# A change to a kernel

A Trainium2 kernel in Tile. Each change is traced through the code before it is run; then its result is given, and at the end why.

## The inputs

From the reference program:

~~~python
D_MODEL = 1024
BATCH = 1
SEQ = 1024
DEPTH = 4
N_MIXERS = 3
EPS = 1e-6
N_A = (DEPTH + 2) // 3
N_B = (DEPTH + 1) // 3
N_C = DEPTH // 3
HG_HEADS = 8
HG_DK = D_MODEL // HG_HEADS
HG_DV = D_MODEL // HG_HEADS
HG_CHUNK = 64
HG_IN = 4 * D_MODEL
SW_HEADS = 16
SW_KV_HEADS = 4
SW_GROUP = SW_HEADS // SW_KV_HEADS
SW_DH = 64
SW_WINDOW = 128
SW_BLOCK = 128
SW_QW = SW_HEADS * SW_DH
SW_KVW = SW_KV_HEADS * SW_DH
SW_IN = 2 * SW_QW + 2 * SW_KVW
ROPE_THETA = 10000.0
POS_OFFSET_MAX = 4096
GD_QK_HEADS = 8
GD_V_HEADS = 16
GD_DK = 128
GD_DV = 128
GD_CONV = 4
GD_CHUNK = 64
GD_QKW = GD_QK_HEADS * GD_DK
GD_VW = GD_V_HEADS * GD_DV
GD_QKV = 2 * GD_QKW + GD_VW
GD_IN = GD_QKV + GD_VW + 2 * GD_V_HEADS
kernel_name = 'hybrid_hgrn2_swa_sink_gdn_interleaved'
~~~

The reference program's inputs, by name, type and shape:

~~~text
x: float32 [1, 1024, 1024]
c: float32 [1, 1024]
positions: int32 [1, 1024]
hgrn_lb: float32 [4, 1024]
ada_w: float32 [4, 1024, 3072]
ada_b: float32 [4, 3072]
norm_g: float32 [4, 1024]
hg_in_w: float32 [2, 1024, 4096]
hg_out_w: float32 [2, 1024, 1024]
hg_onorm: float32 [2, 128]
sw_in_w: float32 [1, 1024, 2560]
sw_out_w: float32 [1, 1024, 1024]
sw_qnorm: float32 [1, 64]
sw_knorm: float32 [1, 64]
sw_sinks: float32 [1, 16]
gd_in_w: float32 [1, 1024, 6176]
gd_out_w: float32 [1, 2048, 1024]
gd_conv_w: float32 [1, 4, 4096]
gd_a_log: float32 [1, 16]
gd_dt_bias: float32 [1, 16]
gd_onorm: float32 [1, 128]
~~~

## The kernel

This version passes the check below. Parts that the changes do not touch are left out, as marked.

~~~python
import math
from contextlib import ExitStack
import numpy as np
import concourse.bass as bass
import concourse.tile as tile
from concourse import mybir
from concourse.masks import make_identity
from concourse._compat import with_exitstack
F32 = mybir.dt.float32
F32R = mybir.dt.float32r
BF16 = mybir.dt.bfloat16
I32 = mybir.dt.int32
# ... lines 13 to 17 left out
P = 128
T = 1024
D = 1024
KT = D // P
HT = 512
NC = HT // P
EPS = 1e-6
RSQRT_MAGIC = float(0x5F3759DF)
RAW, WB = 3, 4
NB = {"n_acc": 1, "n_sq": 2}
# ... lines 28 to 30 left out
PRH, PRS, PR = 150, 200, (150, 150)
# ... lines 32 to 37 left out
    for _ in g:
# ... lines 39 to 43 left out
    for _ in range(n):
# ... lines 45 to 61 left out
class Trunk:
    def __init__(self, ctx, tc, ins):
# ... lines 64 to 67 left out
        self.wp = pool("wp")
# ... lines 69 to 75 left out
        self.pd = self.dram.tile([D, T], F32, name="pd")
# ... lines 77 to 91 left out
    def open_norm(self):
        self.nst = ExitStack()
        self.np = self.nst.enter_context(self.tc.tile_pool(name="np", bufs=1, reuse_waits="tile", side="right"))
# ... lines 95 to 103 left out
    def tied(self, mms):
        with self.burst():
            first = mms[0]()
            with self.tc.issue_after(first.ins):
                for m in mms[1:]:
                    m()
    def psum(self, tag, name, bufs):
        return self.ps.tile([P, HT], F32, name=name, tag=tag, bufs=bufs)
# ... lines 112 to 114 left out
    def rsqrt(self, x, n, tag, pool=None):
        nc, pool = self.nc, pool or self.sm
        y = pool.tile([P, n], F32, name="rs_y", tag=tag + "y", bufs=2)
        t = pool.tile([P, n], F32, name="rs_t", tag=tag + "t", bufs=2)
        nc.vector.tensor_scalar(y.bitcast(I32), x.bitcast(I32), -0.5, RSQRT_MAGIC, ALU.mult, ALU.add)
        for _ in range(3):
            nc.vector.scalar_tensor_tensor(t, y, -0.5, x, ALU.mult, ALU.mult)
            nc.vector.tensor_tensor(t, t, y, ALU.mult)
            nc.vector.scalar_tensor_tensor(y, t, 1.5, y, ALU.add, ALU.mult)
        return y
    def load_w(self, src, scale=None):
        nc = self.nc
        shape = list(src.shape)
        raw = self.wp.tile([P, HT], F32, name="w_raw", tag="raw", bufs=RAW)
        hi = self.wp.tile([P, HT], F32R, name="w_hi", tag="whi", bufs=WB)
        lo = self.wp.tile([P, HT], F32R, name="w_lo", tag="wlo", bufs=WB)
        raw, hi, lo = (x[:, :math.prod(shape[1:])] for x in (raw, hi, lo))
        if len(shape) == 3:
            raw, hi, lo = (x.rearrange("p (a b) -> p a b", a=shape[1]) for x in (raw, hi, lo))
        with self.tc.high_priority(offset=self.pw):
            nc.sync.dma_start(raw, src)
            if scale is None:
                nc.scalar.copy(hi, raw)
                nc.vector.tensor_tensor(lo, raw, hi.bitcast(F32), ALU.subtract)
            else:
                nc.scalar.activation(hi, raw, AF.Copy, scale=scale)
                nc.vector.scalar_tensor_tensor(lo, raw, scale, hi.bitcast(F32), ALU.mult, ALU.subtract)
# ... lines 142 to 151 left out
    def mm3(self, out, a, b, start, stop):
        mm = self.nc.tensor.matmul
        mm(out, a[0], b[0], start=start, stop=False)
        mm(out, a[0], b[1], start=False, stop=False)
        mm(out, a[1], b[0], start=False, stop=stop)
    def setup(self, tmp):
        nc, const, ins = self.nc, self.const, self.ins
        self.ident = const.tile([P, P], F32, name="ident")
        make_identity(nc, self.ident)
# ... lines 161 to 163 left out
        rows = tmp.tile([96, P], F32, name="rows")
# ... lines 165 to 169 left out
        brows = tmp.tile([96, P], F32, name="brows")
        nc.sync.dma_start(brows, ins["ada_b"].rearrange("l (k p) -> (l k) p", p=P))
        self.par = const.tile([P, 96], F32, name="par")
        pt = self.psum("tr", "par_ps", 1)
        nc.tensor.transpose(pt[:, :75], rows[:75, :], self.ident[:75, :75])
        nc.tensor.transpose(pt[:, 128:224], brows, self.ident[:96, :96])
# ... lines 176 to 181 left out
        m = tmp.tile([P, 8], F32, name="lb_m")
        e = tmp.tile([P, 4, 8], F32, name="lb_e")
        s = tmp.tile([P, 8], F32, name="lb_s")
# ... lines 185 to 187 left out
        for l in range(4):
            nc.vector.tensor_tensor(e[:, l, :], lb[:, l, :], m, ALU.subtract)
# ... lines 190 to 200 left out
        nc.vector.tensor_tensor(self.lb, self.lb, e[:, 0, :], ALU.subtract)
        self.omlb = const.tile([P, 8], F32, name="omlb")
        nc.vector.tensor_scalar(self.omlb, self.lb, -1.0, 1.0, ALU.mult, ALU.add)
    def conv_taps(self, sp):
# ... lines 205 to 207 left out
        pt = self.psum("tr", "taps_ps", 1)
        nc.tensor.transpose(pt[:, :P], rows, self.ident)
        self.taps = self.const.tile([P, P], F32, name="taps")
        nc.vector.tensor_copy(self.taps, pt[:, :P])
    def level_masks(self):
# ... lines 213 to 217 left out
        lmask = const.tile([P, 7 * 64], U8, name="lmask")
        self.eye32 = const.tile([P, P], F32, name="eye32")
        nc.vector.tensor_tensor(a, ti, si, ALU.subtract)
        nc.vector.tensor_scalar(self.eye32, a, 0, None, ALU.is_equal)
        self.lmask, o = {}, 0
        for l, nb in ((0, 2), (1, 4), (3, 4)):
# ... lines 224 to 226 left out
            nc.vector.tensor_tensor(a, b, a, ALU.subtract)
            for n in range(1, nb):
                w = P * (nb - n) // nb
                m = lmask[:, o:o + w].rearrange("p (q b j) -> p q b j", b=nb - n, j=j)
                nc.vector.tensor_scalar(m, a.rearrange("p (q b j) -> p q b j", b=nb, j=j)[:, :, n:, :], n, None, ALU.is_equal)
                self.lmask[l, n] = m
                o += w
    def load_x(self, sp, hf):
        nc = self.nc
        x = self.ins["x"].rearrange("o t d -> (o t) d")
        self.open_x(hf)
        ssq = sp.tile([P, NC], F32, name=f"x_ssq{hf}")
        n = 0
        for c in range(NC):
            tt, ts = hf * NC + c, slice(c * P, (c + 1) * P)
            xt = sp.tile([P, D], F32, name="x_in", tag="x_in", bufs=3)
            nc.sync.dma_start(xt, x[tt * P:(tt + 1) * P, :])
            sq = sp.tile([P, D], F32, name="x_sq", tag="x_sq", bufs=1)
            nc.scalar.activation(sq, xt, AF.Square, accum_out=ssq[:, c:c + 1])
            for g in range(2):
                pt = self.proj_ps("x_ps")
                for k in range(4):
                    nc.tensor.transpose(pt[:, k * P:(k + 1) * P], xt[:, (4 * g + k) * P:(4 * g + k + 1) * P], self.ident)
                dst = self.x[hf][:, 4 * g:4 * g + 4, ts]
                src = pt.rearrange("p (k t) -> p k t", k=4)
                (nc.scalar.copy if n % 2 else nc.vector.tensor_copy)(dst, src)
                n += 1
        return ssq
    def store_x(self, out, hf):
        nc = self.nc
        o = out.rearrange("o t d -> (o t) d")
        with self.tc.tile_pool(name=f"out{hf}", bufs=1, reuse_waits="tile", side="right") as op:
# ... lines 259 to 265 stand in the diff
                    (nc.scalar.copy if c % 2 else nc.vector.tensor_copy)(xo, pt)
                    nc.sync.dma_start(o[t0:t0 + P, g * HT:(g + 1) * HT], xo)
    def rope_tables(self, sp):
        nc, ins = self.nc, self.ins
        tmp = lambda name: sp.tile([P, 8, 32], F32, name="rope_" + name)
        pi = sp.tile([8, P], I32, name="pos_i", tag="pos_i", bufs=1)
        pf = sp.tile([8, P], F32, name="pos_f", tag="pos_f", bufs=1)
        nc.sync.dma_start(pi, ins["positions"].rearrange("o (n p) -> (o n) p", p=P))
        nc.vector.tensor_copy(pf, pi)
        pt = self.psum("tr", "pos_ps", 1)
        nc.tensor.transpose(pt[:, :8], pf, self.ident[:8, :8])
        pos = sp.tile([P, 8], F32, name="pos", tag="pos", bufs=1)
        nc.vector.tensor_copy(pos, pt[:, :8])
        invf = sp.tile([P, 32], F32, name="invf", tag="invf", bufs=1)
        f = [np.float32(10000.0 ** (-n / 64)) for n in range(0, 64, 2)]
        for n in range(32):
            nc.gpsimd.memset(invf[:, n:n + 1], float(f[n]))
        ang = tmp("ang")
        nc.vector.tensor_tensor(ang, pos[:, :, None].to_broadcast([P, 8, 32]), invf[:, None, :].to_broadcast([P, 8, 32]), ALU.mult)
        n_ = tmp("rev")
        big = 12582912.0
        nc.vector.tensor_scalar(n_, ang, 1.0 / (2 * math.pi), big, ALU.mult, ALU.add)
        nc.vector.tensor_scalar(n_, n_, big, None, ALU.subtract)
        c1 = 6.28125
        c2 = float(np.float32(math.floor((2 * math.pi - c1) * 2 ** 20) / 2 ** 20))
# ... lines 291 to 294 left out
        cs = tmp("cs")
# ... lines 296 to 303 left out
        for nm, sc in (("sw_qnorm", 0.125), ("sw_knorm", 1.0)):
            g = sp.tile([P, 64], F32, name="g_" + nm, tag="g_" + nm, bufs=1)
            nc.sync.dma_start(g, ins[nm].to_broadcast([P, 64]))
# ... lines 307 to 311 left out
            for a in range(2):
                o = slice(a * 32, a * 32 + 32)
                gg = lambda b: gb[:, b:b + 1, :].to_broadcast([P, 8, 32])
# ... lines 315 to 317 left out
            self.rope.append(self.dram.tile([P, 1024], F32, name="rope_" + nm))
            nc.gpsimd.dma_start(self.rope[-1], cs_)
    def ada_first(self, i, sp, steps):
        nc = self.nc
        w = self.ins["ada_w"][i].rearrange("(k p) n -> p k n", p=P)
        for part, pe in steps:
# ... lines 324 to 327 left out
            if pe:
                pr = self.psum("lev", "ada_row", 2)
# ... lines 330 to 332 left out
                nc.scalar.copy(acc, pr[0:1, :])
# ... lines 334 to 343 left out
    def ada(self, i, parts):
# ... lines 345 to 348 left out
        for part in parts:
            acc = self.adap.tile([P, HT], F32, name="ada_acc", tag="acc", bufs=1)
            for k in range(KT):
                wt = self.wp.tile([P, HT], F32, name="ada_w", tag="raw", bufs=RAW)
# ... lines 353 to 355 left out
            at = self.wp.tile([P, HT], F32, name="ada_t", tag="raw", bufs=RAW)
            nc.vector.transpose(at, acc)
            nc.vector.tensor_reduce(red[:, part - p0, :], at.rearrange("p (j r) -> p j r", r=32), AX.X, ALU.add)
            if part == parts[-1]:
                pm = self.psum("tr", "ada_ps", 1)[:, :16 * (p1 - p0)]
                nc.tensor.matmul(pm, self.eye32, red.rearrange("p a j -> p (a j)"), start=True, stop=True)
                pv = pm.rearrange("p (a m) -> p a m", m=4)
                for m in range(4):
                    ms = slice(m * 32, (m + 1) * 32)
                    nc.vector.tensor_tensor(self.mod[ms, i, 4 * p0:4 * p1], pv[ms, :, m], self.adab[ms, i * 24 + 4 * p0:i * 24 + 4 * p1], ALU.add)
# ... lines 366 to 368 left out
    def ada_cols(self, i, part, acc):
        nc = self.nc
        pm = self.psum("tr", "ada_ps", 1)
# ... lines 372 to 382 left out
    def gate(self, i, k):
        return self.mod[:, i, 16 + k:17 + k]
    def norm_stats(self, hf, ssq=None):
        nc = self.nc
        x = self.x[hf]
        tmp = lambda name: self.np.tile([P, HT], F32, name=name, tag=name, bufs=NB[name])
        ms = self.sm.tile([P, NC], F32, name="n_ms", tag="n_ms", bufs=2)
        if ssq is None:
            acc = tmp("n_acc")
            for k in range(KT):
                if k == 0:
                    nc.scalar.activation(acc, x[:, k, :], AF.Square)
                else:
                    sq = tmp("n_sq")
                    nc.scalar.activation(sq, x[:, k, :], AF.Square)
                    nc.vector.tensor_tensor(acc, acc, sq, ALU.add)
            pc = self.psum("tr", "n_ps", 1)
            for c in range(NC):
                nc.tensor.matmul(pc[:, c:c + 1], acc[:, c * P:(c + 1) * P], self.ones[:, 0:1], start=True, stop=True)
            ssq = pc[:, 0:NC]
        nc.vector.tensor_scalar(ms, ssq, 1.0 / D, EPS, ALU.mult, ALU.add)
        r = self.rsqrt(ms, NC, "n")
        dg = tmp("n_sq").rearrange("p (c t) -> p c t", c=NC)
        nc.vector.tensor_tensor(dg, self.ident[:, None, :].to_broadcast([P, NC, P]), r[:, :, None].to_broadcast([P, NC, P]), ALU.mult)
# ... lines 407 to 409 left out
    def norm_apply(self, i, hf, rb):
# ... lines 411 to 414 left out
        for k in range(KT):
            t = self.psum("lev", "n_t", 2)
            G, S = self.gcol[:, i, k:k + 1], self.shift(i, k)
# ... lines 418 to 421 left out
    def proj_fm(self, w, c0, evac, halves=(0, 1)):
        w = self.pre.pop(c0, None) or self.load_cols(w, c0)
        for hf in halves:
# ... lines 425 to 434 left out
    def rest(self, i, w_out, ks, os, hf, scale=None):
        ws = [[self.load_w(w_out[k * P:(k + 1) * P, a * HT:(a + 1) * HT], scale) for a in range(2)] for k in ks]
        for j in range(KT):
            ps = self.proj_ps("out_ps")
            for n, (w, o) in enumerate(zip(ws, os)):
                a = [x[:, (j % 4) * P:(j % 4 + 1) * P] for x in w[j // 4]]
                self.mm3(ps, a, o, n == 0, n == len(ws) - 1)
                yield 650
            xj = self.x[hf][:, j, :]
            self.nc.vector.scalar_tensor_tensor(xj, ps, self.gate(i, j), xj, ALU.mult, ALU.add)
    def gdn(self, i, side):
# ... lines 446 to 448 left out
        gp = st.enter_context(self.tc.tile_pool(name="gdn", bufs=1, reuse_waits="tile"))
        U, H, C = 8, 16, 8
        bufs = GB
        def tl(tag, dt=F32):
            return gp.tile([P, HT], dt, name=f"gd_{tag}", tag=tag, bufs=bufs[tag])
# ... lines 454 to 456 left out
        raw = self.wp.tile([P, HT], F32, name="w_raw", tag="raw", bufs=RAW)[:, :KT * 32].rearrange("p (k n) -> p k n", k=KT)
# ... lines 458 to 466 left out
        def decays():
# ... lines 468 to 511 left out
            pd = self.psum("lev", "d_ps", 2)
# ... lines 513 to 559 left out
        def proj_kq(u, dd, halves=((0, 1),)):
            if not dd:
                dd.update(k=[0, 0], q=[0, 0], kt=[0, 0], v={})
                dd["ms"] = gp.tile([P, 2 * C], F32, name="gd_ms", tag="ms", bufs=2)
# ... lines 564 to 581 left out
            ms = dd["ms"]
# ... lines 583 to 606 left out
        def proj_z(u, dd, halves=(0, 1)):
# ... lines 608 to 614 left out
        def inverse(u, dd):
# ... lines 616 to 648 left out
            A = gp.tile([P, 1024], F32, name="gd_A", tag="blk", bufs=1)
# ... lines 650 to 694 left out
            self.tied([f for g in range(N) for f in (
# ... lines 696 to 698 left out
            nc.scalar.copy(Z[R[1], :, 0:32], za[R[1]])
# ... lines 700 to 703 left out
            self.tied([lambda g=g, q=q: nc.tensor.matmul(z[q, g % 8, :], uv[lo, g, up], Z[lo, g, :], start=True, stop=True)
# ... lines 705 to 707 left out
            nc.scalar.copy(Z[up, 0:8], z[up])
# ... lines 709 to 711 left out
            self.tied([lambda g=g, q=q: nc.tensor.matmul(z[q, g % 8, :], Z[up, g, :], uv[up, g, up], start=True, stop=True)
                       for n in range(8) for g, q in ((n + 8, up), (n, lo))])
            nc.scalar.copy(uv[lo, 0:8, up], z[lo])
            nc.vector.tensor_copy(uv[lo, 8:16, up], z[up])
            yield 900
        def finish(u, dd, hf, ot, ms):
# ... lines 718 to 721 left out
            nc.vector.scalar_tensor_tensor(ms, ms, 1.0 / P, s2[:, None, :].to_broadcast([P, 2, NC]), ALU.mult, ALU.mult)
            nc.vector.tensor_scalar(ms, ms, EPS, None, ALU.add)
            r = self.rsqrt(ms.rearrange("p a c -> p (a c)"), 2 * NC, "go", gp)
            nc.vector.scalar_tensor_tensor(f, r.rearrange("p (a c) -> p a c", a=2), 0.5, sc[:, None, :].to_broadcast([P, 2, NC]), ALU.mult, ALU.mult)
            for a in range(2):
                ov = ot[:, :, a * P:(a + 1) * P].rearrange("p c (b r) -> p c b r", b=4)
                on, ob = tl("of"), tl("of")
                nc.vector.tensor_tensor(on.rearrange("p (b c r) -> p c b r", b=4, c=NC), ov, f[:, a, :, None, None].to_broadcast([P, NC, 4, 32]), ALU.mult)
                nc.vector.transpose(ob, on)
                dst = place(od, 2 * u + a, hf).rearrange("(b q) (d t) -> d q b t", b=4, d=4)
                for d in range(4):
                    nc.sync.dma_start(dst[d], ob[d * 32:(d + 1) * 32].rearrange("q (b t) -> q b t", b=4))
                yield 1
        def scan(u, dd):
            S = None
            f256 = lambda name: gp.tile([P, 256], F32, name="gd_" + name, tag="f256", bufs=bufs["f256"])
            hd = [slice(a * P, (a + 1) * P) for a in range(2)]
            for n in range(C):
                hf, c = n // NC, n % NC
                if c == 0:
                    ot = gp.tile([P, NC, 256], F32, name="gd_ot", tag="ot", bufs=bufs["ot"])
                    ms = gp.tile([P, 2, NC], F32, name="gd_oms", tag="oms", bufs=2)
                cs = slice(c * P, (c + 1) * P)
                po = self.psum("o", "w_ps", 1)
                qse = None
                if S is not None:
                    pks = self.psum("s", "ks_ps", 1)
                    nc.tensor.matmul(pks[:, 0:256], dd["k"][hf][:, cs], S, start=True, stop=True)
                    nc.tensor.matmul(pks[:, 256:512], dd["q"][hf][:, cs], S, start=True, stop=True)
# ... lines 751 to 757 left out
                for a in range(2):
                    rhs = y[:, hd[a]] if S is not None else dd["v"][a, hf][:, cs]
                    nc.tensor.matmul(po[:, hd[a]], dd["u"][a, hf][:, cs], rhs, start=True, stop=True)
                    nc.scalar.activation(ws[:, hd[a]], po[:, hd[a]], AF.Copy, scale=col(dd["gw"], a, n))
                    yield 220
                if n < C - 1:
                    pS = self.psum("ta", "S_ps", 1)
                    nc.tensor.matmul(pS[:, 0:256], dd["kt"][hf][:, cs], ws, start=True, stop=True)
                    Sn = gp.tile([P, 256], F32, name="gd_S", tag="S", bufs=2)
                    for a in range(2):
                        if S is None:
                            nc.vector.tensor_copy(Sn[:, hd[a]], pS[:, hd[a]])
                        else:
                            nc.vector.scalar_tensor_tensor(Sn[:, hd[a]], S[:, hd[a]], col(edl, 2 * u + a, n), pS[:, hd[a]], ALU.mult, ALU.add)
                    S = Sn
                    yield 430
                for a in range(2):
                    nc.scalar.activation(wg[:, hd[a]], po[:, hd[a]], AF.Copy, scale=col(dd["gm"], a, n))
                    nc.tensor.matmul(po[:, 256 + a * P:256 + (a + 1) * P], dd["qk"][a, hf][:, cs], wg[:, hd[a]], start=True, stop=True)
                    yield 220
                if qse is not None:
                    nc.vector.tensor_tensor(ot[:, c, :], po[:, 256:512], qse, ALU.add)
                else:
                    nc.vector.tensor_copy(ot[:, c, :], po[:, 256:512])
                sq = f256("sq")
                for a in range(2):
                    nc.scalar.activation(sq[:, hd[a]], ot[:, c, hd[a]], AF.Square, accum_out=ms[:, a, c:c + 1])
                if c == NC - 1:
                    yield from finish(u, dd, hf, ot, ms)
        w_out, od, on = ins["gd_out_w"][0], self.od[1], self.par[:, 74:75]
        ds = [dict() for _ in range(U)]
# ... lines 789 to 797 left out
        for u in range(U):
            cs = [proj_z(x, ds[x], hv) for x, *hv in ZL[u]]
            tot = 10400 * sum(len(z) - 1 for z in ZL[u])
            if u + 2 < U:
                cs.append(proj_kq(u + 2, ds[u + 2]))
                tot += 20800
            if u + 1 < U:
                cs.append(proj_v(u + 1, ds[u + 1]))
                tot += 20800
            st_ = [(scan(u, ds[u]), 18000, 0, 1, PR[0])]
            if u + 1 < U:
                st_.append((inverse(u + 1, ds[u + 1]), 28000, 0, 1, PR[1]))
            else:
                self.fill_x(0)
                cs += [self.out_load(od, 0, KT, 0, gp, "tmp", 2, (self.zd, "tb", bufs["tb"])), self.out_mm(i, w_out, 0, KT, 0, on), self.out_load(od, 0, KT, 1, gp, "tmp", 2, (self.zd, "tb", bufs["tb"]))]
                tot += 41600
            weave(self.tc, *st_, (chain(*cs), tot, 0, 1, 0), (take(side, NS[2]), NS[2], 0, 1, 0))
        drain(side)
        st.close()
        st = ExitStack()
        tp = st.enter_context(self.tc.tile_pool(name="gdo", bufs=1, reuse_waits="tile"))
        self.fill_x(1)
        yield chain(self.out_mm(i, w_out, 0, KT, 1, on), self.out_load(od, KT, KT, 0, tp, "o_in", 3, (self.zd, "o_z", 3)),
                    self.out_mm(i, w_out, KT, KT, 0, on), self.out_load(od, KT, KT, 1, tp, "o_in", 3, (self.zd, "o_z", 3)))
        yield self.out_mm(i, w_out, KT, KT, 1, on)
        st.close()
        self.pb = 3
    def hgrn2(self, i, side):
        j = i // 3
        w_in = self.ins["hg_in_w"][j].rearrange("(k p) n -> p k n", p=P)
        w_out, od, on = self.ins["hg_out_w"][j], self.od[0], self.par[:, 72 + j:73 + j]
        st = ExitStack()
# ... lines 830 to 836 stand in the diff
            def ev_q(hf, ps):
                sg = tl("tmp")
                nc.scalar.activation(sg, ps, AF.Sigmoid)
                d["q", hf] = mp.tile([P, NG, 48], F32, name="hg_q", tag="q", bufs=bufs["q"])
                gr = lambda x: x.rearrange("p (g t) -> p g t", g=NG)
                nc.vector.tensor_tensor(d["q", hf][:, :, :32], gr(ps), gr(sg), ALU.mult)
            def ev_f(hf, ps):
                f, kg, qf, k0 = tl("f"), tl("kg"), tl("qf"), tl("k0")
                nc.scalar.activation(f, ps, AF.Sigmoid)
                nc.scalar.activation(k0, ps, AF.Sigmoid, scale=-1.0)
                if i:
                    om, lb = self.omlb[:, h:h + 1], self.lb[:, h:h + 1]
                    nc.vector.tensor_scalar(f, f, om, lb, ALU.mult, ALU.add)
                    nc.vector.tensor_scalar(k0, k0, om, None, ALU.mult)
                f2, k2, g2 = (x.rearrange("p (n b) -> p n b", b=2) for x in (f, k0, kg))
                nc.scalar.copy(g2[:, :, 1], k2[:, :, 1])
                nc.vector.tensor_tensor(g2[:, :, 0], k2[:, :, 0], f2[:, :, 1], ALU.mult)
                q = d["q", hf]
                qv = q[:, :, :32].rearrange("p g (n b) -> p g n b", b=2)
                fv, wv = (x.rearrange("p (g n b) -> p g n b", g=NG, b=2) for x in (f, qf))
                nc.vector.tensor_tensor(q[:, :, 32:], qv[:, :, :, 1], fv[:, :, :, 1], ALU.mult)
                nc.vector.tensor_tensor(wv[:, :, :, 0], qv[:, :, :, 0], fv[:, :, :, 0], ALU.mult)
                nc.vector.tensor_tensor(wv[:, :, :, 1], q[:, :, 32:], fv[:, :, :, 0], ALU.mult)
                d["f", hf], d["kg", hf], d["qf", hf], d["k0", hf] = f, kg, qf, k0
            def ev_z(hf, ps):
                sg = tl("tmp")
                nc.scalar.activation(sg, ps, AF.Sigmoid)
                d["zs", hf] = tl("zs")
                nc.vector.tensor_tensor(d["zs", hf], ps, sg, ALU.mult)
            for p in parts:
                yield from self.proj_fm(w_in, "qfvz".index(p) * D + h * P, {"q": ev_q, "f": ev_f, "z": ev_z}[p], halves)
        ats = [mp.tile([P, NC, P], F32, name=f"hg_at{n}") for n in range(2)]
        for t in ats:
            nc.gpsimd.memset(t, 0.0)
        def proj_v(m, halves=(0, 1)):
            ws = self.load_tm(w_in, 2 * D + 2 * m * P)
            for hf in halves:
                v = mp.tile([P, NC, 256], F32, name="hg_v", tag="v", bufs=bufs["v"])
                def ev(tp, ps):
                    nc.scalar.copy(v[:, 2 * (tp % 2):2 * (tp % 2) + 2, :], ps.rearrange("p (c n) -> p c n", c=2))
                yield from self.proj_tm(ws, ev, (2 * hf, 2 * hf + 1))
                for h in (2 * m, 2 * m + 1):
                    ds[h]["v", hf] = v[:, :, (h % 2) * P:(h % 2 + 1) * P]
# ... lines 880 to 1010 stand in the diff
        self.early(chain(proj(0, ds[0], "qf", (0,)), take(gv, 8)))
        drain(chain(gv, proj(0, ds[0], "qf", (1,))))
        for h in range(H - 1):
            ns = 18 if h == 0 else NS[0]
            if h % 2 == 0:
                g = chain(proj(h, ds[h], "z"), proj(h + 1, ds[h + 1], "qfz"))
            else:
                g = chain(proj(h + 1, ds[h + 1], "qf"), proj_v((h + 1) // 2))
            weave(self.tc, (mix(h, ds[h]), 16000, 0, 1, PRH), (g, 41600, 0, 1, 0), (take(side, ns), ns, 0, 1, 0))
        drain(side)
        for hf in range(2):
            a = self.out_mm(i, w_out, 0, HA, hf, on)
            if hf == 0:
                a = chain(self.out_load(od, 0, HA, 0, mp, "tmp", bufs["tmp"]), a, self.out_load(od, 0, HA, 1, mp, "tmp", bufs["tmp"]))
            weave(self.tc, (mix(H - 1, ds[H - 1], (hf,)), 9250, 0, SPH, PRH), (a, HA * 5200, 0, 1, 0))
            yield self.rest(i, w_out, range(HA, H), [ds[h]["o", hf] for h in range(HA, H)], hf, on)
        st.close()
    def proj_tm(self, ws, evac, tps=range(4)):
        for tp in tps:
            ps = self.proj_ps("projt_ps")
            for t2 in range(2):
                tt = 2 * tp + t2
                hf, ts = tt // 4, slice((tt % 4) * P, (tt % 4 + 1) * P)
                for k in range(KT):
# ... lines 1035 to 1040 left out
    def out_load(self, od, k0, nk, hf, pool, tag, nb, gates=None):
        nc = self.nc
        sl = slice(hf * HT, (hf + 1) * HT)
        hi, lo = self.oo[k0, hf] = self.hslot("o_hi"), self.hslot("o_lo")
        for k in range(nk):
            t = pool.tile([P, HT], F32, name="o_in", tag=tag, bufs=nb)
            nc.sync.dma_start(t, od[(k0 + k) * P:(k0 + k + 1) * P, sl])
            if gates:
                zd, ztag, znb = gates
                z = pool.tile([P, HT], F32, name="o_z", tag=ztag, bufs=znb)
                nc.sync.dma_start(z, zd[(k0 + k) * P:(k0 + k + 1) * P, sl])
                v4 = lambda x, o: x.rearrange(f"p ({o} r) -> p c a r", c=NC, a=4)
                nc.vector.tensor_tensor(v4(z, "c a"), v4(t, "a c"), v4(z, "c a"), ALU.mult)
                t = z
            nc.scalar.copy(hi[:, k, :], t)
            nc.vector.tensor_tensor(lo[:, k, :], t, hi[:, k, :].bitcast(F32), ALU.subtract)
            yield 1
    def out_mm(self, i, w_out, k0, nk, hf, scale=None):
        hi, lo = self.oo[k0, hf]
        wo = w_out.rearrange("(k p) n -> p k n", p=P)[:, k0:k0 + nk, :]
        for j in range(KT):
# ... lines 1062 to 1068 left out
            self.nc.vector.scalar_tensor_tensor(xj, ps, self.gate(i, j), xj, ALU.mult, ALU.add)
    def swa(self, i, side):
# ... lines 1071 to 1073 left out
        sp = st.enter_context(self.tc.tile_pool(name="swa", bufs=1, reuse_waits="tile"))
        G = 4
        bufs = SB
        def tl(tag, dt=F32, n=HT):
            return sp.tile([P, n], dt, name=f"sw_{tag}", tag=tag, bufs=bufs[tag])
        tabs = [sp.tile([P, 1024], F32, name="rq"), tl("sm", n=1024)]
# ... lines 1080 to 1083 left out
        nc.sync.dma_start(sink, ins["sw_sinks"].to_broadcast([P, 16]))
        band, identb = sp.tile([P, 256], BF16, name="band"), sp.tile([P, P], BF16, name="identb")
        nc.vector.tensor_copy(identb, self.ident)
# ... lines 1087 to 1098 left out
        def rotate(tp, ps, cg, sg, out=None):
            p4 = ps.rearrange("p (t h d) -> p t h d", t=2, h=4)
            a, b = tl("tmp"), tl("tmp")
            a4, b4 = (x.rearrange("p (t h d) -> p t h d", t=2, h=4) for x in (a, b))
            bc = lambda tb, s: tb[:, 2 * tp:2 * tp + 2, None, s].to_broadcast([P, 2, 4, s.stop - s.start])
            nc.vector.tensor_tensor(a4, p4, bc(cg, slice(0, 64)), ALU.mult)
            nc.vector.tensor_tensor(b4[:, :, :, 0:32], p4[:, :, :, 32:64], bc(sg, slice(0, 32)), ALU.mult)
            nc.vector.tensor_tensor(b4[:, :, :, 32:64], p4[:, :, :, 0:32], bc(sg, slice(32, 64)), ALU.mult)
            out = a if out is None else out
            nc.vector.tensor_tensor(out, a, b, ALU.add)
            return out
        def sumsq(ps, out):
            sq = tl("tmp")
            nc.scalar.activation(sq, ps, AF.Square)
            nc.vector.tensor_reduce(out, sq.rearrange("p (a d) -> p a d", d=64), AX.X, ALU.add)
        ks = {}
        def ev_k(tp, ps):
            if tp % 2 == 0:
                ks["ms"] = sp.tile([P, 16], F32, name="k_ms", tag="k_ms", bufs=1)
            sumsq(ps, ks["ms"][:, (tp % 2) * 8:(tp % 2) * 8 + 8])
# ... lines 1119 to 1121 left out
            nc.vector.tensor_scalar(ks["ms"], ks["ms"], 1.0 / 64, EPS, ALU.mult, ALU.add)
            r = self.rsqrt(ks["ms"], 16, "q", sp)
            for n in range(2):
                kr = ks[n].rearrange("p (a d) -> p a d", d=64)
                nc.vector.tensor_tensor(kr, kr, r[:, n * 8:n * 8 + 8, None].to_broadcast([P, 8, 64]), ALU.mult)
                for t2 in range(2):
                    pt = self.psum("tr", "kt_ps", 1)
                    for h in range(4):
                        nc.tensor.transpose(pt[:64, h * P:(h + 1) * P], kr[:, t2 * 4 + h, :], self.ident)
                    t0 = 2 * (tp - 1 + n) + t2
                    ts = slice(t0 * P, (t0 + 1) * P)
                    p4 = pt.rearrange("p (h t) -> p h t", h=4)
                    for dst, src in ((k012[:, :3, ts], p4[:64, :3]), (k3[:, ts], p4[:64, 3])):
                        nc.scalar.copy(dst[:64], src)
                        nc.vector.tensor_tensor(dst[64:], src, dst[:64].bitcast(F32), ALU.subtract)
        def ev_v(tp, ps):
            v2 = slice(2 * tp, 2 * tp + 2)
            p3 = ps.rearrange("p (t n) -> p t n", t=2)
            nc.scalar.copy(v[:, v2, :], p3)
        def proj_q(g, d, tps=range(4)):
            def ev_q(tp, ps):
                hf = tp // 2
                if tp % 2 == 0:
                    d["q"][hf] = tl("q", n=4 * 256)
                    d["ms"] = sp.tile([P, 16], F32, name="q_ms", tag="q_ms", bufs=2)
                sumsq(ps, d["ms"][:, (tp % 2) * 8:(tp % 2) * 8 + 8])
                rotate(tp, ps, cgq, sgq, d["q"][hf][:, (tp % 2) * HT:(tp % 2 + 1) * HT])
                if tp % 2 == 1:
                    nc.vector.tensor_scalar(d["ms"], d["ms"], 1.0 / 64, EPS, ALU.mult, ALU.add)
# ... lines 1151 to 1159 left out
                    nc.vector.scalar_tensor_tensor(d["zs"][hf][:, m, :], th, 1.0, ps, ALU.add, ALU.mult)
                c0 = 1536 + g * 256 + m * P
                yield from self.proj_fm(w_in, c0, ev_z)
        def mix(g, d, halves=(0, 1)):
            vg = v[:, :, g * 64:(g + 1) * 64]
            sk = sink[:, 4 * g:4 * g + 4]
            for n in range(4 * halves[0], 4 * halves[-1] + 4):
                hf, nn = n // 4, n % 4
                k0 = P if n == 0 else 0
# ... lines 1169 to 1180 left out
                st_ = sp.tile([P, 4, 4], F32, name="sw_st", tag="sw_st", bufs=3)
# ... lines 1182 to 1206 left out
                po = self.psum("o", "pv_ps", 1)[:, :256].rearrange("p (m t) -> p m t", m=2)
# ... lines 1208 to 1220 left out
                if nn == 0:
                    of = tl("of", n=2 * HT).rearrange("p (m t) -> p m t", m=2)
                nc.vector.tensor_tensor(of[:, :, cs], po, d["zs"][hf][:, :, cs], ALU.mult)
                if nn == 3 and g == G - 1:
                    ohi, olo = tl("of", F32R, 2 * HT), tl("of", F32R, 2 * HT)
# ... lines 1226 to 1247 left out
        for hf in range(2):
            self.fill_x(hf)
        for hf in range(2):
# ... lines 1251 to 1257 left out
def trunk(ctx: ExitStack, tc: tile.TileContext, x, c, positions, hgrn_lb, ada_w, ada_b, norm_g,
# ... lines 1259 to 1266 left out
    with tc.tile_pool(name="start", bufs=1, reuse_waits="tile") as sp:
# ... lines 1268 to 1291 left out
        for hf, t in enumerate(body):
# ... lines 1293 to 1310 left out
def kernel(**inputs):
# ... lines 1312 to 1318 left out
    for name in _INS:
        a = _np.ascontiguousarray(inputs[name])
        arrays[f"in_{name}_dram"] = a
        args.append(nc.dram_tensor(f"in_{name}_dram", a.shape, _mybir.dt.from_np(a.dtype), kind="ExternalInput").ap())
    for n, (shape, dtype) in enumerate(_OUTS):
        dt = _mybir.dt.from_np(_np.dtype(dtype))
        args.append(nc.dram_tensor(f"out_{n}_dram", shape, dt, kind="ExternalOutput").ap())
# ... lines 1326 to 1329 left out
~~~

## The check

Each version is built for the chip and then run in the instruction-level simulator with its race detector on. The run must end, and the outputs must be finite and agree with the reference within bounds. A version can fail by a data race, a semaphore race, a deadlock, NaN or inf, wrong values, a read of memory that it has not written, or a refusal by the build. The simulator fills memory that was never written with NaN and refuses most reads of bytes that still belong to an earlier tile. Tile gives a tile its slot at its first write; tiles of one tag take their slots in the order in which the code first writes them, while other ready work may be reordered; a deadlock over slots is found when the kernel is built. The race detector takes semaphore waits and drains, with what follows from them, as order. Queue order serves between TensorE's matmuls and transposes, except in the row-tile case below; on another engine it does not order a compute instruction's write after an earlier compute instruction's read, whatever the distance. It also counts as data races, when nothing orders them, two engines on one PSUM bank and 32-partition quadrant, reads included; two matmuls from different row tiles of one tiling mode into one bank and quadrant; and two Pool instructions in which different Q7 cores both read or both write the same 16 partitions, the cores being counted from each operand's start partition. A wait on an engine's compute instruction covers its earlier compute instructions. Most reads of SBUF or PSUM bytes last written under another tensor's name are refused, padding included.

## Change 1, to the kernel above

~~~diff
--- before.py
+++ after.py
@@ -259,7 +259,10 @@
             for g in range(2):
                 for c in range(NC):
                     t0 = (hf * NC + c) * P
-                    xo = op.tile([P, HT], F32, name="x_out", tag="x_out", bufs=5)
+                    if hf and c % 2:
+                        xo = self.wp.tile([P, HT], F32, name="x_raw", tag="raw", bufs=RAW)
+                    else:
+                        xo = op.tile([P, HT], F32, name="x_out", tag="x_out", bufs=3)
                     pt = self.proj_ps("xo_ps")
                     for k in range(4):
                         nc.tensor.transpose(pt[:, k * P:(k + 1) * P], self.x[hf][:, 4 * g + k, c * P:(c + 1) * P], self.ident)
@@ -830,7 +833,7 @@
         mp = st.enter_context(self.tc.tile_pool(name=f"hg{i}", bufs=1, reuse_waits="tile"))
         nc = self.nc
         H, HA, NG = 8, 7, 4 * NC
-        bufs = {"X": 1, "q": 3, "f": 3, "kg": 3, "qf": 3, "tmp": 3, "v": 3, "zs": 4, "kht": 1, "k0": 2}
+        bufs = {"X": 2, "q": 3, "f": 2, "kg": 4, "qf": 4, "tmp": 3, "v": 3, "zs": 4, "kht": 1, "k0": 2}
         def tl(tag, dt=F32):
             return mp.tile([P, HT], dt, name=f"hg_{tag}", tag=tag, bufs=bufs[tag])
         def proj(h, d, parts, halves=(0, 1)):
@@ -880,131 +883,147 @@
         v4 = lambda x, o: x.rearrange(f"p ({o} r) -> p c b r", c=NC, b=4)
         pend = []
         def gate():
-            h, hf, z = pend.pop()
+            h, hf, z = pend.pop(0)
             rows = (slice(h * P, (h + 1) * P), slice(hf * HT, (hf + 1) * HT))
             t = tl("tmp")
             nc.sync.dma_start(t, self.pd[rows])
             nc.vector.tensor_tensor(v4(z, "c b"), v4(t, "b c"), v4(z, "c b"), ALU.mult)
             nc.sync.dma_start(od[rows], z)
-        def mix(h, d, halves=(0, 1)):
-            S = d.get("S")
-            for hf in halves:
-                q, f, kg, qf, v = (d[x, hf] for x in ("q", "f", "kg", "qf", "v"))
-                k0 = d["k0", hf]
-                at = ats[hf]
-                A = mp.tile([P, P], F32, name="hg_A", tag="hg_A", bufs=2)
-                def products(*xks):
-                    pl = self.psum("lev", "lev_ps", 2)[:, :192 * len(xks)].rearrange("p (n t) -> p n t", t=192)
-                    def mm(n, c, g):
-                        (x, k), gs = xks[n], slice(g * 32, (g + 1) * 32)
-                        return nc.tensor.matmul(pl[gs, n, c * 48:(c + 1) * 48], k[:, c * P + g * 32:c * P + (g + 1) * 32], x[:, 4 * c + g, :], start=True, stop=True)
-                    self.tied([lambda n=n, c=c, g=g: mm(n, c, g) for n in range(len(xks)) for c in range(NC) for g in range(4)])
-                    return pl
-                fv = f.rearrange("p (n b) -> p n b", b=2)
-                F = mp.tile([P, HT // 2], F32, name="hg_F", tag="hg_F", bufs=2)
-                nc.vector.tensor_tensor(F, fv[:, :, 0], fv[:, :, 1], ALU.mult)
-                for l in (1, 3, 5):
-                    j = 1 << l
-                    nq = HT // (4 * j)
-                    qv, kv = (x.rearrange("p (n b j) -> p n b j", b=4, j=j) for x in (qf, kg))
-                    Fv = F.rearrange("p (n b) -> p n b", b=4)
-                    bc = lambda b0, b1, w: Fv[:, :, b0:b1, None].to_broadcast([P, nq, w, j])
-                    nx = 7 if j == 32 else 6
-                    X = mp.tile([P, NC * 7 * 32], F32, name="hg_X", tag="hg_X", bufs=bufs["X"])[:, :nq * nx * j]
-                    xv = X.rearrange("p (n b j) -> p n b j", b=nx, j=j)
-                    nc.scalar.copy(xv[:, :, 0:3, :], qv[:, :, 1:4, :])
-                    nc.vector.tensor_tensor(xv[:, :, 3:5, :], qv[:, :, 2:4, :], bc(1, 3, 2), ALU.mult)
-                    nc.vector.tensor_tensor(xv[:, :, nx - 1, :], xv[:, :, 4, :], bc(1, 2, 1)[:, :, 0, :], ALU.mult)
-                    if j < 32:
-                        xg = X.rearrange("p (g t) -> p g t", g=NG)
-                        pl = products((xg, kg), (q, k0)) if l == 1 else products((xg, kg))
-                        if l == 1:
-                            pv = pl[:, 1].rearrange("p (c t) -> p c t", c=NC)
-                            nc.vector.tensor_tensor(A.rearrange("p (c t) -> p c t", c=NC), pv[:, :, :32], self.eye32.rearrange("p (c t) -> p c t", c=NC), ALU.mult)
-                            av = A.rearrange("p (c n b) -> p c n b", c=NC, b=2)[:, :, :, 1]
-                            nc.vector.copy_predicated(av, self.lmask[0, 1].rearrange("p (c n) b j -> p c (n b j)", c=NC), pv[:, :, 32:])
-                        pv = pl[:, 0].rearrange("p (n b j) -> p n b j", b=6, j=j)
-                        av = A.rearrange("p (n b j) -> p n b j", b=4, j=j)
-                        for n, b0 in ((1, 0), (2, 3), (3, 5)):
-                            nc.vector.copy_predicated(av[:, :, n:, :], self.lmask[l, n], pv[:, :, b0:b0 + 4 - n, :])
-                        yield 700
+        def level_1(d, hf):
+            fv = d["f", hf].rearrange("p (n b) -> p n b", b=2)
+            F = mp.tile([P, HT // 2], F32, name="hg_F", tag="hg_F", bufs=2)
+            nc.vector.tensor_tensor(F, fv[:, :, 0], fv[:, :, 1], ALU.mult)
+            d["F", hf] = F
+            d["A", hf] = mp.tile([P, P], F32, name="hg_A", tag="hg_A", bufs=2)
+        def level(d, hf, l):
+            q, kg, qf, k0, F, A = (d[x, hf] for x in ("q", "kg", "qf", "k0", "F", "A"))
+            at, j = ats[hf], 1 << l
+            nq = HT // (4 * j)
+            qv, kv = (x.rearrange("p (n b j) -> p n b j", b=4, j=j) for x in (qf, kg))
+            Fv = F.rearrange("p (n b) -> p n b", b=4)
+            bc = lambda b0, b1, w: Fv[:, :, b0:b1, None].to_broadcast([P, nq, w, j])
+            nx = 7 if j == 32 else 6
+            X = mp.tile([P, NC * 7 * 32], F32, name="hg_X", tag="hg_X", bufs=bufs["X"])[:, :nq * nx * j]
+            xv = X.rearrange("p (n b j) -> p n b j", b=nx, j=j)
+            nc.scalar.copy(xv[:, :, 0:3, :], qv[:, :, 1:4, :])
+            nc.vector.tensor_tensor(xv[:, :, 3:5, :], qv[:, :, 2:4, :], bc(1, 3, 2), ALU.mult)
+            nc.vector.tensor_tensor(xv[:, :, nx - 1, :], xv[:, :, 4, :], bc(1, 2, 1)[:, :, 0, :], ALU.mult)
+            if j < 32:
+                xks = [(X.rearrange("p (g t) -> p g t", g=NG), kg)] + ([(q, k0)] if l == 1 else [])
+                pl = self.psum("lev", "lev_ps", 2)[:, :192 * len(xks)].rearrange("p (n t) -> p n t", t=192)
+                def mm(n, c, g):
+                    (x, k), gs = xks[n], slice(g * 32, (g + 1) * 32)
+                    return nc.tensor.matmul(pl[gs, n, c * 48:(c + 1) * 48], k[:, c * P + g * 32:c * P + (g + 1) * 32], x[:, 4 * c + g, :], start=True, stop=True)
+                mms = [lambda n=n, c=c, g=g: mm(n, c, g) for n in range(len(xks)) for c in range(NC) for g in range(4)]
+            else:
+                for g in range(4):
+                    gs = slice(g * 32, (g + 1) * 32)
+                    nc.gpsimd.tensor_copy(at[gs, :, gs], A[gs].rearrange("p (c t) -> p c t", c=NC))
+                pl = self.psum("lev", "lev_ps", 2).rearrange("p (c b t) -> p c b t", c=NC, t=32)
+                def mm(c, k, g, x, b):
+                    return nc.tensor.matmul(pl[g * 32:(g + 1) * 32, c, b], kg[:, c * P + k * 32:c * P + (k + 1) * 32], xv[:, c, x, :], start=True, stop=True)
+                mms = [lambda c=c, m=m: mm(c, *m) for c in range(NC) for m in (
+                    (0, 3, slice(6, 7), slice(3, 4)), (0, 0, slice(0, 4, 3), slice(1, 3)),
+                    (1, 1, slice(1, 5, 3), slice(2, 4)), (2, 2, slice(2, 3), slice(3, 4)))]
+            def rest():
+                if l == 1:
+                    pv = pl[:, 1].rearrange("p (c t) -> p c t", c=NC)
+                    nc.vector.tensor_tensor(A.rearrange("p (c t) -> p c t", c=NC), pv[:, :, :32], self.eye32.rearrange("p (c t) -> p c t", c=NC), ALU.mult)
+                    av = A.rearrange("p (c n b) -> p c n b", c=NC, b=2)[:, :, :, 1]
+                    nc.vector.copy_predicated(av, self.lmask[0, 1].rearrange("p (c n) b j -> p c (n b j)", c=NC), pv[:, :, 32:])
+                if j < 32:
+                    pv = pl[:, 0].rearrange("p (n b j) -> p n b j", b=6, j=j)
+                    av = A.rearrange("p (n b j) -> p n b j", b=4, j=j)
+                    for n, b0 in ((1, 0), (2, 3), (3, 5)):
+                        nc.vector.copy_predicated(av[:, :, n:, :], self.lmask[l, n], pv[:, :, b0:b0 + 4 - n, :])
+                else:
+                    for k, g, b0, b1 in ((0, 0, 1, 3), (1, 1, 2, 4), (2, 2, 3, 4), (0, 3, 3, 4)):
+                        nc.scalar.copy(at[k * 32:(k + 1) * 32, :, b0 * 32:b1 * 32], pl[g * 32:(g + 1) * 32, :, b0:b1, :].rearrange("p c b t -> p c (b t)"))
+                for b in (2, 1):
+                    nc.vector.tensor_tensor(Fv[:, :, b], Fv[:, :, b], Fv[:, :, b + 1], ALU.mult)
+                nc.vector.tensor_tensor(qv[:, :, 1, :], qv[:, :, 1, :], bc(0, 1, 1)[:, :, 0, :], ALU.mult)
+                nc.vector.tensor_tensor(qv[:, :, 2:4, :], xv[:, :, 3::nx - 4, :], bc(0, 1, 2), ALU.mult)
+                nc.vector.tensor_tensor(kv[:, :, 0:3, :], kv[:, :, 0:3, :], bc(1, 4, 3), ALU.mult)
+                Fn = mp.tile([P, nq], F32, name="hg_F", tag=f"hg_F{l}", bufs=2)
+                nc.vector.tensor_tensor(Fn, Fv[:, :, 0], Fv[:, :, 1], ALU.mult)
+                d["F", hf] = Fn
+            return mms, rest
+        def outputs(h, d, hf):
+            kg, qf, v, at, F, S = d["kg", hf], d["qf", hf], d["v", hf], ats[hf], d["F", hf], d.get("S")
+            pt = self.psum("tr", "kh_ps", 1)
+            for c in range(NC):
+                cs = slice(c * P, (c + 1) * P)
+                nc.tensor.transpose(pt[:, cs], kg[:, cs], self.ident)
+            yield 436
+            kht = tl("kht")
+            nc.scalar.copy(kht, pt)
+            po = self.psum("o", "o_ps", 1)
+            ssq = mp.tile([P, NC], F32, name="hg_ssq", tag="hg_ssq", bufs=2)
+            on = tl("tmp")
+            for c in range(NC):
+                cs = slice(c * P, (c + 1) * P)
+                if S is not None:
+                    nc.tensor.matmul(po[:, cs], qf[:, cs], S, start=True, stop=False)
+                nc.tensor.matmul(po[:, cs], at[:, c, :], v[:, c, :], start=S is None, stop=True)
+                yield 436
+                if not (hf == 1 and c == NC - 1):
+                    pS = self.psum("s", "s_ps", 1)
+                    nc.tensor.matmul(pS[:, :P], kht[:, cs], v[:, c, :], start=True, stop=True)
+                    Sn = mp.tile([P, P], F32, name="hg_S", tag="hg_S", bufs=3)
+                    if S is None:
+                        nc.vector.tensor_copy(Sn, pS[:, :P])
                     else:
-                        for g in range(4):
-                            gs = slice(g * 32, (g + 1) * 32)
-                            nc.gpsimd.tensor_copy(at[gs, :, gs], A[gs].rearrange("p (c t) -> p c t", c=NC))
-                        pl = self.psum("lev", "lev_ps", 2).rearrange("p (c b t) -> p c b t", c=NC, t=32)
-                        def mm(c, k, g, x, b):
-                            return nc.tensor.matmul(pl[g * 32:(g + 1) * 32, c, b], kg[:, c * P + k * 32:c * P + (k + 1) * 32], xv[:, c, x, :], start=True, stop=True)
-                        self.tied([lambda c=c, m=m: mm(c, *m) for c in range(NC) for m in (
-                            (0, 3, slice(6, 7), slice(3, 4)), (0, 0, slice(0, 4, 3), slice(1, 3)),
-                            (1, 1, slice(1, 5, 3), slice(2, 4)), (2, 2, slice(2, 3), slice(3, 4)))])
-                        for k, g, b0, b1 in ((0, 0, 1, 3), (1, 1, 2, 4), (2, 2, 3, 4), (0, 3, 3, 4)):
-                            nc.scalar.copy(at[k * 32:(k + 1) * 32, :, b0 * 32:b1 * 32], pl[g * 32:(g + 1) * 32, :, b0:b1, :].rearrange("p c b t -> p c (b t)"))
-                        yield 900
-                    if l == 3 and pend:
-                        gate()
-                    for b in (2, 1):
-                        nc.vector.tensor_tensor(Fv[:, :, b], Fv[:, :, b], Fv[:, :, b + 1], ALU.mult)
-                    nc.vector.tensor_tensor(qv[:, :, 1, :], qv[:, :, 1, :], bc(0, 1, 1)[:, :, 0, :], ALU.mult)
-                    nc.vector.tensor_tensor(qv[:, :, 2:4, :], xv[:, :, 3::nx - 4, :], bc(0, 1, 2), ALU.mult)
-                    nc.vector.tensor_tensor(kv[:, :, 0:3, :], kv[:, :, 0:3, :], bc(1, 4, 3), ALU.mult)
-                    Fn = mp.tile([P, nq], F32, name="hg_F", tag=f"hg_F{l}", bufs=2)
-                    nc.vector.tensor_tensor(Fn, Fv[:, :, 0], Fv[:, :, 1], ALU.mult)
-                    F = Fn
-                    yield 1
-                pt = self.psum("tr", "kh_ps", 1)
+                        nc.vector.scalar_tensor_tensor(Sn, S, F[:, c:c + 1], pS[:, :P], ALU.mult, ALU.add)
+                    S = Sn
+                    yield 218
+                nc.scalar.activation(on[:, cs], po[:, cs], AF.Square, accum_out=ssq[:, c:c + 1])
+            ms = mp.tile([P, NC], F32, name="hg_ms", tag="hg_ms", bufs=2)
+            nc.vector.tensor_scalar(ms, ssq, 1.0 / P, EPS, ALU.mult, ALU.add)
+            r = self.rsqrt(ms, NC, "hg", mp)
+            if h < HA:
+                nc.vector.tensor_tensor(v4(on, "b c"), v4(po, "c b"), r[:, :, None, None].to_broadcast([P, NC, 4, 32]), ALU.mult)
+                ob = tl("tmp")
+                nc.vector.transpose(ob, on)
+                dst = self.pd[h * P:(h + 1) * P, hf * HT:(hf + 1) * HT].rearrange("(b q) (a t) -> a q b t", b=4, a=4)
+                for a in range(4):
+                    nc.sync.dma_start(dst[a], ob[a * 32:(a + 1) * 32].rearrange("q (b t) -> q b t", b=4))
+                pend.append((h, hf, d["zs", hf]))
+            else:
+                nc.vector.tensor_tensor(on.rearrange("p (c t) -> p c t", c=NC), po.rearrange("p (c t) -> p c t", c=NC), r[:, :, None].to_broadcast([P, NC, P]), ALU.mult)
+                pt = self.psum("tr", "ot_ps", 1)
                 for c in range(NC):
                     cs = slice(c * P, (c + 1) * P)
-                    nc.tensor.transpose(pt[:, cs], kg[:, cs], self.ident)
+                    nc.tensor.transpose(pt[:, cs], on[:, cs], self.ident)
                 yield 436
-                kht = tl("kht")
-                nc.scalar.copy(kht, pt)
-                po = self.psum("o", "o_ps", 1)
-                ssq = mp.tile([P, NC], F32, name="hg_ssq", tag="hg_ssq", bufs=2)
-                on = tl("tmp")
-                for c in range(NC):
-                    cs = slice(c * P, (c + 1) * P)
-                    if S is not None:
-                        nc.tensor.matmul(po[:, cs], qf[:, cs], S, start=True, stop=False)
-                    nc.tensor.matmul(po[:, cs], at[:, c, :], v[:, c, :], start=S is None, stop=True)
-                    yield 436
-                    if not (hf == 1 and c == NC - 1):
-                        pS = self.psum("s", "s_ps", 1)
-                        nc.tensor.matmul(pS[:, :P], kht[:, cs], v[:, c, :], start=True, stop=True)
-                        Sn = mp.tile([P, P], F32, name="hg_S", tag="hg_S", bufs=3)
-                        if S is None:
-                            nc.vector.tensor_copy(Sn, pS[:, :P])
-                        else:
-                            nc.vector.scalar_tensor_tensor(Sn, S, F[:, c:c + 1], pS[:, :P], ALU.mult, ALU.add)
-                        S = Sn
-                        yield 218
-                    nc.scalar.activation(on[:, cs], po[:, cs], AF.Square, accum_out=ssq[:, c:c + 1])
-                ms = mp.tile([P, NC], F32, name="hg_ms", tag="hg_ms", bufs=2)
-                nc.vector.tensor_scalar(ms, ssq, 1.0 / P, EPS, ALU.mult, ALU.add)
-                r = self.rsqrt(ms, NC, "hg", mp)
-                if h < HA:
-                    nc.vector.tensor_tensor(v4(on, "b c"), v4(po, "c b"), r[:, :, None, None].to_broadcast([P, NC, 4, 32]), ALU.mult)
-                    ob = tl("tmp")
-                    nc.vector.transpose(ob, on)
-                    dst = self.pd[h * P:(h + 1) * P, hf * HT:(hf + 1) * HT].rearrange("(b q) (a t) -> a q b t", b=4, a=4)
-                    for a in range(4):
-                        nc.sync.dma_start(dst[a], ob[a * 32:(a + 1) * 32].rearrange("q (b t) -> q b t", b=4))
-                    pend.append((h, hf, d["zs", hf]))
-                else:
-                    nc.vector.tensor_tensor(on.rearrange("p (c t) -> p c t", c=NC), po.rearrange("p (c t) -> p c t", c=NC), r[:, :, None].to_broadcast([P, NC, P]), ALU.mult)
-                    pt = self.psum("tr", "ot_ps", 1)
-                    for c in range(NC):
-                        cs = slice(c * P, (c + 1) * P)
-                        nc.tensor.transpose(pt[:, cs], on[:, cs], self.ident)
-                    yield 436
-                    of = tl("tmp")
-                    nc.vector.tensor_tensor(of, pt, d["zs", hf], ALU.mult)
-                    ohi, olo = tl("f", F32R), tl("f", F32R)
-                    nc.scalar.copy(ohi, of)
-                    nc.vector.tensor_tensor(olo, of, ohi.bitcast(F32), ALU.subtract)
-                    d["o", hf] = (ohi, olo)
-                d["S"] = S
-                yield 1
+                of = tl("tmp")
+                nc.vector.tensor_tensor(of, pt, d["zs", hf], ALU.mult)
+                ohi, olo = tl("f", F32R), tl("f", F32R)
+                nc.scalar.copy(ohi, of)
+                nc.vector.tensor_tensor(olo, of, ohi.bitcast(F32), ALU.subtract)
+                d["o", hf] = (ohi, olo)
+            d["S"] = S
+            yield 1
+        def mix(h, d, halves=(0, 1)):
+            for hf in halves:
+                level_1(d, hf)
+            steps = [[(halves[0], 1)], [(halves[0], 3)], [(halves[0], 5)], []]
+            for hf in halves[1:]:
+                for n, l in ((1, 1), (2, 3), (3, 5)):
+                    steps[n].append((hf, l))
+            for n, st_ in enumerate(steps):
+                ls = [level(d, hf, l) for hf, l in st_]
+                if ls:
+                    self.tied([m for mms, _ in ls[::-1] for m in mms])
+                    yield 700 + 300 * len(ls)
+                if n == 1 and pend:
+                    gate()
+                for _, rest in ls:
+                    rest()
+                    yield 1
+                if n == 3 and ls:
+                    gate()
+                if n > 1 and n - 2 < len(halves):
+                    yield from outputs(h, d, halves[n - 2])
         ds = [dict() for _ in range(H)]
         drain(self.last)
         gv = proj_v(0)
~~~

### Trace

1. Hunks in order.
 - `store_x`: for `hf` = 1 and odd `c`, the output tile moves to tag "raw" of `self.wp` (RAW = 3). "x_out" falls from 5 to 3 slots.
 - `bufs` in `hgrn2`: X 1→2, f 3→2, kg 3→4, qf 3→4.
 - `gate`: `pend.pop()` becomes `pend.pop(0)`.
 - `mix` is split into `level_1`, `level`, `rest` and `outputs`. The halves are skewed by one level, and two "lev" PSUM tiles go into one `tied` group with the later half's matmuls first.

2. `store_x`. The "x_raw" tile is [128, 512] F32, the shape of "w_raw". The copy from `pt` fills all 512 columns before `dma_start(o[...], xo)` reads them, so no bytes of a weight are read under the new name. Odd `c` takes `nc.scalar.copy`, even `c` the Vector copy; both may read PSUM. Four odd tiles (2 groups × c = 1, 3) rotate over 3 slots, each released by its own DMA. `self.wp` belongs to the class and not to the "out" pool, so closing `op` leaves it alone.

3. Space. Per partition, f gives back 2048 B, kg and qf add 4096 B, and X adds 4·7·32·4 = 3584 B: +5632 B in the hg pool. The out pool gives back 2·2048 = 4096 B. The other pools' totals are left out, so the sum cannot be formed; this stays an open risk.

4. Step schedule. With halves (0, 1), `steps` is [(0,1)], [(0,3),(1,1)], [(0,5),(1,3)], [(1,5)]. `outputs` runs for half 0 at n = 2 and half 1 at n = 3, each after its own l = 5 `rest`. With halves (0,) or (1,) there is one chain: `outputs` at n = 2, and at n = 3 `ls` is empty and 1 < 1 is false. Every level of a half is built after the previous level's `rest`, so X reads the updated qf and `Fv` the new F.

5. F sizes: 256 → nq 64 (l=1) → 16 (l=3) → 4 (l=5), and `F[:, c:c + 1]` needs NC = 4. Each `d["F", hf]` is replaced in `rest`, before the next `level` or `outputs` fetches it. Tag "hg_F" holds both halves' first products in 2 slots. A also has 2 slots: A(0) is last read by the Pool copies at n = 2, A(1) at n = 3.

6. Closures. `mm`, `xks`, `pl`, `xv`, `kg` and `l` are locals of one `level` call, and the lambdas bind n, c, g or m by default argument. Deferred calling in `tied` therefore picks up the right half.

7. PSUM. Could two "lev" tiles in one tied group block each other? At n = 1 the first writes are (1,1), then (0,3), into two slots. The earlier tile of head h, (0,1), was fully read by `rest` at n = 0. The readers of (1,1) do not need (0,3). A side tile holding a slot only delays the second, unless it needs a third itself, and nothing printed shows that. Every matmul is start=True with stop=True, so clearing has_written harms no partial sum. K is 128 throughout, so no two row tiles meet. The two tiles are in different banks.

8. X: (0,3) and (1,1) are both live until their `rest`, in 2 slots; n = 2 reuses them afterwards. `xv[:, :, 3::nx - 4]` gives 3, 5 for nx 6 and 3, 6 for nx 7, all written.

9. `gate` on an empty list? Head 0: n = 1 has `pend` empty and is guarded; n = 2 appends (0,0); n = 3 pops it; then (0,1) is appended. Head 1 pops (0,1) at n = 1, appends (1,0), pops it, and appends (1,1). Head 6 ends with (6,1). Head 7 half 0 pops that at n = 1, and its unconditional `gate` is never reached because `ls` is empty. Never empty.

10. DRAM order. `out_load(od, 0, HA, 0)` needs (6,0), gated in head 6. `out_load(..., 1)` comes after a whole `out_mm` in its chain, while (6,1) is gated about 1400 cycles of yields into mix(7). The write precedes the read in the code.

11. `d["zs", hf]` must exist at the append. For even h, proj(h,"z") leads the 41600 chain and takes about 10400, a quarter. The first append stands at about 700 + 1300 + 1300 + 3050, roughly 6350 of 16000, later than the old position near 5350. For head 7 the z came with head 6's chain. The zs slots: (h+1,1) takes that of (h-1,1), gated at n = 1 of head h. This holds.

12. kg and qf with 4 slots: two of h, two of h+1; those of h-1 end in `outputs(h-1)`. k0 (2) and q (3): k0(h+1,1) waits for the l = 1 matmul of (h,1), which needs nothing of head h+1. v(m+1,1) waits for `outputs(h,0)`, which is likewise independent of the projection.

13. f with 2 slots, ordinary heads: both f tiles are last read by the two `level_1` products at the start of mix, so f(h+1,·) finds slots.

14. f in head 7 is the sharp place. `mix(7, .., (0,))` ends in `ohi, olo = tl("f", F32R), tl("f", F32R)`. The slots hold f(7,0) and f(7,1). ohi takes f(7,0)'s. olo needs f(7,1)'s, whose last reader is `level_1(d, 1)` in the second mix, later in the code. With 3 slots this did not arise. Is it a cycle? That product reads f(7,1), written in head 6's weave, and first-writes an "hg_F" tile in F(6,1)'s slot, free once head 6's l = 1 `rest` is done. Tag order for "hg_F" holds, since F(7,0) is already written. It depends on neither olo nor anything after it, so it is ready work that may be placed before olo's subtraction on the Vector queue. No cycle.

15. Half 1's ohi and olo take the slots of ohi0 and olo0, released by `self.rest(..., 0)`. Formerly olo1 already waited on that same reader, and the `rest` is yielded before the second half's mix. The lines consuming it are left out.

16. `ats`: each half has its own tile. The Pool copies for one `gs` read and write the same 32 partitions with the same cores every time; different `gs` touch disjoint partitions. The older memset and the readers of `at` are ordered as tracked tile accesses.

17. Weighing. No order is lost, no name is read unwritten, and no pop is empty. The riskiest new access is olo0 in f(7,1)'s slot, closed by `nc.vector.tensor_tensor(F, fv[:, :, 0], fv[:, :, 1], ALU.mult)` being ready early. Remaining risks are a slot deadlock there and the unseen space total. The forecast is a pass.

Verdict before the run: it passes the check (chance of passing: 77 in 100).

### Result

The version passed the check. It also gave the right result on a Trainium2 chip.

## Why change 1 passed

A near version produced NaN or inf:

~~~text
NonfiniteError: od0_76 has 65536 nan elements, 100%
~~~

From that version to this one:

~~~diff
--- before.py
+++ after.py
@@ -1016,9 +1016,11 @@
                     self.tied([m for mms, _ in ls[::-1] for m in mms])
                     yield 700 + 300 * len(ls)
-                if n < 2 and halves[0] == 0 and pend:
+                if n == 1 and pend:
                     gate()
                 for _, rest in ls:
                     rest()
                     yield 1
+                if n == 3 and ls:
+                    gate()
                 if n > 1 and n - 2 < len(halves):
                     yield from outputs(h, d, halves[n - 2])
~~~

The easiest place to break is DRAM data crossing from head 6 to the output projection. `out_load(od, 0, HA, 0, ...)` leads its chain, woven with `mix(H - 1, ds[H - 1], (hf,))`, and reads rows that in `hgrn2` only `gate` writes through `nc.sync.dma_start(od[rows], z)`. Its seven loads yield 1 each against a total of `HA * 5200`, so they come almost at once. The line that keeps this right is `if n == 3 and ls: gate()`: with `pend.pop(0)` it gates (6, 0) inside head 6. Only (6, 1) remains, popped at `n == 1` in head 7, while its load follows a whole `out_mm`.

The near version lacked that gate. Under `n < 2 and halves[0] == 0 and pend`, head 6 left both halves pending, and (6, 0) was gated only after head 7's first yield of 1000. The load then came earlier in the code than the write, so Tile had no write to order it after. The message's 65536 elements equal 128 × 512, one head's block for one half, 100% NaN. It names no pair; head 6, half 0 is likely. The order comes from the code; the NaN fill of unwritten memory is the stated behaviour of the simulator.

The trace in hindsight. The forecast was right. Step 10 decided it, with step 9's queue count: (6, 0) is gated in head 6 and (6, 1) before its load.
False, step 10: "about 1400 cycles of yields"; the yields before that gate are 1000 + 1 + 1000 = 2001, still early in 9250.
False, step 11: "700 + 1300 + 1300 + 3050, roughly 6350"; the first yield is 1000, giving 6657 with outputs at 3052. The z chain's quarter still precedes it.
Step 17 named olo's slot as the riskiest access and passed over the gate order.
The pass settles the slot doubt of step 14 and the space sum step 3 left open. Steps 3, 7 and 15 leaned partly on left-out lines.

To carry over. When deferred DRAM writes are queued and flushed at changed points, list what is still queued at the end of the last full iteration, and check that each flush precedes in the code the load of those rows.
